# Moving the expert-output stores from the Pool queue to the Activation queue, with new ordering before the token gather and a reordered weighting step in the expert loop

A Trainium2 kernel in raw Bass, reviewed for correctness before it was run.

## The reference

~~~python
import jax, jax.numpy as jnp
from jax import lax
import numpy as np
D_MODEL = 1024
BATCH = 1
SEQ = 1024
DEPTH = 1
CTX_LEN = 256
GRID_W = 64
MIX_WIDTH = D_MODEL
POOL_WIDTH = MIX_WIDTH // 2
POOL_GROUPS = 4
POOL_GROUP_W = POOL_WIDTH // POOL_GROUPS
POOL_WINDOWS = (2, 4, 8, 16)
GLA_WIDTH = MIX_WIDTH - POOL_WIDTH
GLA_HEADS = 4
GLA_DV = GLA_WIDTH // GLA_HEADS
GLA_DK = GLA_DV // 2
GLA_QK = GLA_HEADS * GLA_DK
GATE_RANK = 16
GATE_NORM = 16.0
CHUNK = 32
N_EXPERTS = 16
N_GROUPS = 4
EXPERTS_PER_GROUP = N_EXPERTS // N_GROUPS
TOP_K = 2
D_EXPERT = D_MODEL // 2
MOE_BLOCK = 128
N_MOD = 6
EPS = 1e-6
IN_SPLITS = (POOL_WIDTH, POOL_WIDTH + GLA_QK, POOL_WIDTH + 2 * GLA_QK,
             POOL_WIDTH + 2 * GLA_QK + GLA_WIDTH, POOL_WIDTH + 2 * GLA_QK + 2 * GLA_WIDTH)
IN_WIDTH = IN_SPLITS[-1] + 2 * GATE_RANK
kernel_name = "hybrid_pool_gla_moe_prefix_dit"
def _rmsnorm(x, gain):
    xf = x.astype(jnp.float32)
    y = xf * lax.rsqrt(jnp.mean(xf * xf, axis=-1, keepdims=True) + EPS)
    return (y * gain.astype(jnp.float32)).astype(x.dtype)
def _modulation(cvec, w_mod, b_mod):
    return jnp.split(jax.nn.silu(cvec) @ w_mod + b_mod, N_MOD, axis=-1)
def _box_mean(u, axis, w):
    L = u.shape[axis]
    idx = np.arange(L)
    lo = np.clip(idx - w // 2, 0, L)
    hi = np.clip(idx + w - w // 2, 0, L)
    pad = [(0, 0)] * u.ndim
    pad[axis] = (1, 0)
    cs = jnp.pad(jnp.cumsum(u, axis=axis), pad)
    total = jnp.take(cs, hi, axis=axis) - jnp.take(cs, lo, axis=axis)
    cnt = (hi - lo).astype(np.float32).reshape((L,) + (1,) * (u.ndim - axis - 1))
    return total / cnt
def _pool_mixer(u, w_pool, pool_scale, grid):
    B, L, _ = u.shape
    uf = u.astype(jnp.float32)
    if grid:
        rows = L // GRID_W
        ug = uf.reshape(B, rows, GRID_W, POOL_GROUPS, POOL_GROUP_W)
        means = [_box_mean(_box_mean(ug[..., g, :], 1, w), 2, w) for g, w in enumerate(POOL_WINDOWS)]
    else:
        ug = uf.reshape(B, L, POOL_GROUPS, POOL_GROUP_W)
        means = [_box_mean(ug[..., g, :], 1, w) for g, w in enumerate(POOL_WINDOWS)]
    pooled = jnp.stack(means, axis=-2).reshape(B, L, POOL_GROUPS, POOL_GROUP_W) \
        - uf.reshape(B, L, POOL_GROUPS, POOL_GROUP_W)
    mixed = jnp.einsum('blgc,gcd->blgd', pooled, w_pool)
    return (mixed.reshape(B, L, POOL_WIDTH) * pool_scale).astype(u.dtype)
def _split_proj(p, w_gk2, b_gk):
    B, L, _ = p.shape
    u, q, k, v, g, r = jnp.split(p, IN_SPLITS, axis=-1)
    heads = lambda t, d: t.reshape(B, L, GLA_HEADS, d).transpose(0, 2, 1, 3)
    q = heads(q, GLA_DK) * (GLA_DK ** -0.5)
    k = heads(k, GLA_DK)
    v = heads(v, GLA_DV)
    r = r.reshape(B, L, 2, GATE_RANK)
    logit = jnp.einsum('blnr,nrk->nblk', r, w_gk2) + b_gk[:, None, None, :]
    lg = jax.nn.log_sigmoid(logit.astype(jnp.float32)) / GATE_NORM
    lg = lg.reshape(2, B, L, GLA_HEADS, GLA_DK).transpose(0, 1, 3, 2, 4)
    return u, q, k, v, g, lg
def _gla_chunked(q, k, v, lg, s0):
    B, H, L, dk = q.shape
    dv = v.shape[-1]
    n = L // CHUNK
    q = q.reshape(B, H, n, CHUNK, dk)
    k = k.reshape(B, H, n, CHUNK, dk)
    v = v.reshape(B, H, n, CHUNK, dv)
    b = jnp.cumsum(lg.reshape(B, H, n, CHUNK, dk), axis=3)
    b_last = b[:, :, :, -1:, :]
    mask = np.tril(np.ones((CHUNK, CHUNK), dtype=bool))[:, :, None]
    decay = jnp.exp(jnp.where(mask, b[..., :, None, :] - b[..., None, :, :], -jnp.inf))
    scores = jnp.einsum('bhnid,bhnjd,bhnijd->bhnij', q, k, decay)
    o_intra = jnp.einsum('bhnij,bhnje->bhnie', scores, v)
    kv = jnp.einsum('bhncd,bhnce->bhnde', k * jnp.exp(b_last - b), v)
    chunk_decay = jnp.exp(b_last[:, :, :, 0, :])
    def step(S, inp):
        a, kvn = inp
        return a[..., None] * S + kvn, S
    s_final, s_prev = lax.scan(step, s0, (jnp.moveaxis(chunk_decay, 2, 0), jnp.moveaxis(kv, 2, 0)))
    s_prev = jnp.moveaxis(s_prev, 0, 2)
    o_inter = jnp.einsum('bhncd,bhnde->bhnce', q * jnp.exp(b), s_prev)
    return (o_intra + o_inter).reshape(B, H, L, dv), s_final
def _mix_out(u, o, g, grid, w_pool, pool_scale, gla_gain, w_out):
    B, L, _ = u.shape
    pool = _pool_mixer(u, w_pool, pool_scale, grid)
    o = _rmsnorm(o, gla_gain).transpose(0, 2, 1, 3).reshape(B, L, GLA_WIDTH)
    gla = (o * jax.nn.silu(g)).astype(u.dtype)
    return jnp.concatenate([pool, gla], axis=-1) @ w_out
def _mixer(hx, hc, w_in, w_gk2, b_gk, w_pool, pool_scale, gla_gain, w_out, need_ctx):
    ux, qx, kx, vx, gx, lgx = _split_proj(hx @ w_in, w_gk2, b_gk)
    uc, qc, kc, vc, gc, lgc = _split_proj(hc @ w_in, w_gk2, b_gk)
    B = hx.shape[0]
    zero = jnp.zeros((B, GLA_HEADS, GLA_DK, GLA_DV), jnp.float32)
    flip = lambda t: jnp.flip(t, axis=2)
    oc_f, s_f = _gla_chunked(qc, kc, vc, lgc[0], zero)
    ox_f, _ = _gla_chunked(qx, kx, vx, lgx[0], s_f)
    oc_b, s_b = _gla_chunked(flip(qc), flip(kc), flip(vc), flip(lgc[1]), zero)
    ox_b, _ = _gla_chunked(flip(qx), flip(kx), flip(vx), flip(lgx[1]), s_b)
    yx = _mix_out(ux, ox_f + flip(ox_b), gx, True, w_pool, pool_scale, gla_gain, w_out)
    yc = _mix_out(uc, oc_f + flip(oc_b), gc, False, w_pool, pool_scale, gla_gain, w_out) if need_ctx else None
    return yx, yc
def _moe(xf, w_router, router_bias, w1, w3, w2):
    T, D = xf.shape
    s = jax.nn.sigmoid((xf @ w_router).astype(jnp.float32))
    sb = (s + router_bias).reshape(T, N_GROUPS, EXPERTS_PER_GROUP)
    group_score = lax.top_k(sb, 2)[0].sum(-1)
    gsel = jnp.argmax(group_score, axis=-1)
    in_group = jnp.take_along_axis(sb, gsel[:, None, None], axis=1)[:, 0]
    _, loc = lax.top_k(in_group, TOP_K)
    eidx = gsel[:, None] * EXPERTS_PER_GROUP + loc
    wts = jnp.take_along_axis(s, eidx, axis=1)
    wts = wts / jnp.sum(wts, axis=-1, keepdims=True)
    flat_e = eidx.reshape(-1)
    order = jnp.argsort(flat_e)
    se = flat_e[order]
    tok = order // TOP_K
    counts = jnp.bincount(flat_e, length=N_EXPERTS)
    padded = (counts + MOE_BLOCK - 1) // MOE_BLOCK * MOE_BLOCK
    start = jnp.cumsum(counts) - counts
    pend = jnp.cumsum(padded)
    pstart = pend - padded
    dest = pstart[se] + (jnp.arange(T * TOP_K) - start[se])
    n_blocks = (T * TOP_K + N_EXPERTS * (MOE_BLOCK - 1) + MOE_BLOCK - 1) // MOE_BLOCK
    xb = jnp.zeros((n_blocks * MOE_BLOCK, D), xf.dtype).at[dest].set(xf[tok])
    block_e = jnp.clip(jnp.searchsorted(pend, jnp.arange(n_blocks) * MOE_BLOCK, side='right'), 0, N_EXPERTS - 1)
    def expert_block(args):
        xblk, e = args
        return (jax.nn.silu(xblk @ w1[e]) * (xblk @ w3[e])) @ w2[e]
    yb = lax.map(expert_block, (xb.reshape(n_blocks, MOE_BLOCK, D), block_e)).reshape(-1, D)
    y = (yb[dest] * wts.reshape(-1)[order][:, None]).astype(xf.dtype)
    return jnp.zeros_like(xf).at[tok].add(y)
def setup_inputs(seed: int = 0) -> dict:
    key = jax.random.key(seed)
    ks = jax.random.split(key, 22)
    nrm = lambda kk, shape, scale: scale * jax.random.normal(kk, shape, jnp.float32)
    return {
        "x": nrm(ks[0], (BATCH, SEQ, D_MODEL), 1.0),
        "c": nrm(ks[1], (BATCH, D_MODEL), 1.0),
        "ctx": nrm(ks[2], (BATCH, CTX_LEN, D_MODEL), 1.0),
        "c_ctx": nrm(ks[3], (D_MODEL,), 1.0),
        "w_mod": nrm(ks[4], (DEPTH, D_MODEL, N_MOD * D_MODEL), 0.5 * D_MODEL ** -0.5),
        "b_mod": nrm(ks[5], (DEPTH, N_MOD * D_MODEL), 0.02),
        "norm1": 1.0 + nrm(ks[6], (DEPTH, D_MODEL), 0.05),
        "norm2": 1.0 + nrm(ks[7], (DEPTH, D_MODEL), 0.05),
        "w_in": nrm(ks[8], (DEPTH, D_MODEL, IN_WIDTH), D_MODEL ** -0.5),
        "w_gk2": nrm(ks[9], (DEPTH, 2, GATE_RANK, GLA_QK), GATE_RANK ** -0.5),
        "b_gk": nrm(ks[10], (DEPTH, 2, GLA_QK), 0.5),
        "w_pool": nrm(ks[11], (DEPTH, POOL_GROUPS, POOL_GROUP_W, POOL_GROUP_W), POOL_GROUP_W ** -0.5),
        "pool_scale": 1.0 + nrm(ks[12], (DEPTH, POOL_WIDTH), 0.1),
        "gla_gain": 1.0 + nrm(ks[13], (DEPTH, GLA_DV), 0.05),
        "w_out": nrm(ks[14], (DEPTH, MIX_WIDTH, D_MODEL), MIX_WIDTH ** -0.5),
        "w_router": nrm(ks[15], (D_MODEL, N_EXPERTS), D_MODEL ** -0.5),
        "router_bias": nrm(ks[16], (N_EXPERTS,), 0.01),
        "w1": nrm(ks[17], (DEPTH, N_EXPERTS, D_MODEL, D_EXPERT), D_MODEL ** -0.5),
        "w3": nrm(ks[18], (DEPTH, N_EXPERTS, D_MODEL, D_EXPERT), D_MODEL ** -0.5),
        "w2": nrm(ks[19], (DEPTH, N_EXPERTS, D_EXPERT, D_MODEL), D_EXPERT ** -0.5),
        "norm_f": 1.0 + nrm(ks[20], (D_MODEL,), 0.05),
    }
def reference(x, c, ctx, c_ctx, w_mod, b_mod, norm1, norm2, w_in, w_gk2, b_gk, w_pool, pool_scale,
              gla_gain, w_out, w_router, router_bias, w1, w3, w2, norm_f):
    B, S, D = x.shape
    for l in range(DEPTH):
        keep_ctx = l < DEPTH - 1
        sx1, cx1, gx1, sx2, cx2, gx2 = [m[:, None, :] for m in _modulation(c, w_mod[l], b_mod[l])]
        sc1, cc1, gc1, sc2, cc2, gc2 = _modulation(c_ctx, w_mod[l], b_mod[l])
        hx = _rmsnorm(x, norm1[l]) * (1.0 + cx1) + sx1
        hc = _rmsnorm(ctx, norm1[l]) * (1.0 + cc1) + sc1
        yx, yc = _mixer(hx, hc, w_in[l], w_gk2[l], b_gk[l], w_pool[l], pool_scale[l], gla_gain[l], w_out[l],
                        keep_ctx)
        x = x + gx1 * yx
        hx = _rmsnorm(x, norm2[l]) * (1.0 + cx2) + sx2
        if keep_ctx:
            ctx = ctx + gc1 * yc
            hc = _rmsnorm(ctx, norm2[l]) * (1.0 + cc2) + sc2
            tokens = jnp.concatenate([hx.reshape(-1, D), hc.reshape(-1, D)], axis=0)
            out = _moe(tokens, w_router, router_bias, w1[l], w3[l], w2[l])
            x = x + gx2 * out[:B * S].reshape(x.shape)
            ctx = ctx + gc2 * out[B * S:].reshape(ctx.shape)
        else:
            x = x + gx2 * _moe(hx.reshape(-1, D), w_router, router_bias, w1[l], w3[l], w2[l]).reshape(x.shape)
    return _rmsnorm(x, norm_f)
_drawn_inputs = setup_inputs
def setup_inputs(seed=0):
    import zlib
    import numpy as np
    out = dict(_drawn_inputs(seed))
    spreads = {}
    factors = {'ctx': 4.025, 'c_ctx': 4.714, 'gla_gain': 3.256}
    for name, (base, spread) in spreads.items():
        noise = np.random.default_rng([zlib.crc32(name.encode()), seed]).standard_normal(out[name].shape)
        drawn = base * np.exp(spread * noise) if base else spread * noise
        out[name] = __import__('jax').numpy.asarray(drawn.astype(out[name].dtype))
    for name, factor in factors.items():
        out[name] = (out[name] * factor).astype(out[name].dtype)
    return out
~~~

## The kernel before

This version failed with a data race:

~~~text
RaceCondition: Single-core race (core 0)
READ(hx_rows) without proper synchronization with prior op WRITE(hx_rows) that updates hx2_stored0 to 64, but this READ only waited on hx2_stored0 >= 48. Both are SDMA packets (numbered per (queue, engine) ring, over the whole run, in the order their producers registered them): prior is packets on HWDGE queue of Activation (qActDynamicHW) engines 0,1,2,3,4,5,6,7,8,9,10,11,12,13,14,15 (#48 on engine 0); current is packet #27 on SWDGE queue 0 (qPoolDynamic) engine 0: different DMA queues, and nothing but a waited semaphore orders packets across queues. Remedy: wait the earlier DMA's semaphore be [cut]
Prior Instruction I-1171 : ACT DMACopy wait:S[hx2_ready]>=7 out=[dt.float32@hx_rows_set+786432:[[1024, 128], [1, 1024]]] in=[dt.float32@arena_set+23552:[[49152, 128], [1, 1024]]] queue=qActDynamicHW mode=Copy oob_is_err=True cce_op=AluOpType.bypass single_packet=False ant_dge_precooked=True  update:S[hx2_stored0]+=16
Current Instruction I-499 :  PL DMACopy out=[dt.float32@arena_set+45056:[[49152, 128], [1, 1024]]] in=[dt.float32@hx_rows_set:[[1024, 1024], [1, 1024]], dt.int32@block_tok_set:[[1, 128], [1, 1]], R[Pool_last_index_497]] queue=qPoolDynamic mode=Copy oob_is_err=True cce_op=AluOpType.bypass single_packet=False ant_dge_precooked=False  update:S[gathered]+=16
~~~

Parts that the change does not touch are left out, as marked.

~~~python
from contextlib import ExitStack
import numpy as np
import concourse.bass as bass
from concourse import mybir
F32 = mybir.dt.float32
I32 = mybir.dt.int32
F32R = mybir.dt.float32r
ALU = mybir.AluOpType
ACT = mybir.ActivationFunctionType
AX = mybir.AxisListType
P = 128
D = 1024
KC = D // P
NX = 8
NCT = 2
NT = NX + NCT
N_MOD = 6
EPS = 1e-6
GRID_W = 64
GRID_H = NX * P // GRID_W
WINDOWS = (2, 4, 8, 16)
NG = len(WINDOWS)
HALF = 512
HEADS = 4
DV = 128
DK = 64
QK = HEADS * DK
RANK2 = 32
GATE_NORM = 16.0
COL_U, COL_Q, COL_V, COL_G, COL_R = 0, HALF, HALF + 2 * QK, 2 * HALF + 2 * QK, 3 * HALF + 2 * QK
MID = P // 2
NE = 16
NGR = 4
MAXB = 31
NB = MAXB + 1
UNIT = KC * HALF
BIG = 1.0e30
# ... lines 38 to 45 left out
def hybrid_block(nc, x, c, ctx_in, c_ctx, w_mod, b_mod, norm1, norm2, w_in, w_gk2, b_gk, w_pool,
                 pool_scale, gla_gain, w_out, w_router, router_bias, w1, w3, w2, norm_f, inv_counts, out):
    with ExitStack() as stack:
        def sb(name, shape, dt=F32):
            return stack.enter_context(nc.sbuf_tensor(name, shape, dt))
        def sem(name):
            return stack.enter_context(nc.semaphore(name))
        ARENA = 49152
        with nc.sbuf_tensor("arena", [P, ARENA], F32) as arena:
# ... lines 55 to 58 left out
        RING = 2
        LATE, SPARE = RING, RING + 1
        O_HX = RING * UNIT
        O_S = O_HX + KC * NT * P
# ... lines 63 to 65 left out
        O_F = O_S + NX * HALF
        O_Q = O_F + 4096
        qdec = at(O_Q, "p (t d a i) -> p t d a i", NX * HALF, t=NX, d=2, a=2)
        O_K = O_Q + NX * HALF
        kdec = at(O_K, "p (t d a i) -> p t d a i", NT * HALF, t=NT, d=2, a=2)
        O_V = O_K + NT * HALF
        vals = at(O_V, "p (t n) -> p t n", NT * HALF, t=NT)
        O_G = O_V + NT * HALF
        gate = at(O_G, "p (t n) -> p t n", NX * HALF, t=NX)
        O_U = O_G + NX * HALF
# ... lines 76 to 101 left out
        PLACES = 4
# ... lines 103 to 114 left out
        O_E = O_U
# ... lines 116 to 121 left out
        hsil = at(O_E + D + HALF, None, HALF)
        ysb = at(O_E + 2 * D, "p (s n) -> p s n", 2 * D, s=2)
        YS = 4
        y1 = at(O_Q, "p (s n) -> p s n", YS * D, s=YS)
        y2 = at(O_Q + YS * D, "p (s n) -> p s n", YS * D, s=YS)
        fin = at(4 * D, "p (s n) -> p s n", 2 * D, s=2)
        sqf = at(6 * D, None, D)
        nfb = at(7 * D, None, D)
        ident = sb("ident", [P, P])
        mask = sb("mask", [P, 2, P])
        tri = sb("tri", [P, 2, P + 1])
        midc = sb("midc", [P, 2])
        small = sb("small", [P, 85])
        ktok = sb("ktok", [P, 2, 2, P])
        sqg = ktok[:, :, :, :].rearrange("p h a n -> p h (a n)")
        rlT = sb("rlT", [NE, P])
        logit = sb("logit", [P, NX, NE])
        silu_c = sb("silu_c", [P, KC, 2])
        mod = sb("mod", [P, 2, KC, 2])
        a1 = sb("a1", [P, KC, 2])
        stat = sb("stat", [P, 4 * NT + 8])
        expo = sb("expo", [P, 4])
        dec1 = sb("dec1", [P, NT, 2, 2])
        dec2 = sb("dec2", [P, NT, 2, 2])
        dec = sb("dec", [P, NT, 2, 2])
        state = sb("state", [P, 2, 2, DV])
        bmod_row = ktok[0:1].rearrange("p h a n -> p (h a n)")
        norm2_row = state[0:1].rearrange("p d a n -> p (d a n)")
        ost = sb("ost", [P, 12])
        wp = sb("wp", [P, NG, P])
        icnt = sb("icnt", [P, NG, GRID_H + GRID_W])
        w_rt = sb("w_rt", [P, KC, NE])
        bias_b = sb("bias_b", [P, NE])
        ps = stack.enter_context(nc.psum_tensor("ps", [P, 8, 512], F32))
        hx_dram = nc.dram_tensor("hx_rows", [NX * P, D], F32).ap()
        x_dram = nc.dram_tensor("x_rows", [NX * P, D], F32).ap()
        y_dram = nc.dram_tensor("y_rows", [NB * P, D], F32).ap()
        m_dram = nc.dram_tensor("mod_rows_dram", [8, HALF], F32).ap()
        names = """consts small_loaded small_turned small_ready silu_ready mod_used mod_row mod_turned mod_added mod_ready
            macc_ready mrow_done mrow_ready m_chain n2_loaded bmod_loaded mrow_stored bcast_loaded g2_loaded nf_loaded
            ss_ready pow_ready scaled turned hx_a hx_v
            rw_loaded gk_loaded r_done rT_ready lg_done lg_min lg_exp lg_ln sp_ready cum_done cum_read
            proj_done ev_a ev_v pool_w_loaded
            kt_done kt_ready kv_done state_step state_saved s_chain
            sc_done sc_masked s_summed o_done osq_ready oss_ready opow_ready on_ready og_ready ot_done mixg_ready
            box_chain pooled mixp_done mixp_ready
            y_done gated x2_ready ss2_ready pow2_ready hx2_ready hx2_turned hx2T_ready logit_done rl_ready rl_turned rl_out sig_ready
            r_chain route_ready rank_done slots_done table_ready
            tok_ready tok_seen high_seen split_seen load_seen gathered x_turned xh_ready xT_ready l1a_half l1a l1b l1c silu_done hid_a hid_b hta htb
            hTh_a hTh_b hT_a hT_b
            l2_half l2_done y_out y_filled x2_stored x2_back y_ready
            fin_add fss_ready fpow_ready fout_ready""".split()
        S = {n: sem(n) for n in names}
        row_loaded = [sem(f"row_loaded{t}") for t in range(NT)]
        ring_loaded = [sem(f"ring_loaded{i}") for i in range(RING + 2)]
        hx2_stored, y_stored, stored = (
            [sem(f"{n}{i}") for i in range(2)]
            for n in ("hx2_stored", "y_stored", "stored"))
        fin_loaded = [sem(f"fin_loaded{i}") for i in range(YS)]
        w_loaded, w_high, w_split = ([sem(f"{n}_{w}") for w in ("w1", "w3", "w2")] for n in ("w_loaded", "w_high", "w_split"))
        def half_of(j, unit, k):
            if j == 1:
                return unit.rearrange("p (k n) -> p k n", k=KC)[:, :, k * 256:(k + 1) * 256]
            return unit[:, k * (UNIT // 2):(k + 1) * (UNIT // 2)]
        def link(eng, chain, ins):
            name, count = chain
            count[0] += 1
            ins.then_inc(S[name], 1)
            eng.wait_ge(S[name], count[0])
        wmod_v = w_mod[0].rearrange("(k p) n -> p k n", p=P)
        win_v = w_in[0].rearrange("(k p) n -> p k n", p=P)
        wout_v = w_out[0].rearrange("(k p) n -> p k n", p=P)
        units = ([(("mod", 0), 0), (("mod", 1), 1), (("mod", 2), LATE), (("mod", 3), SPARE), (("v", 0), 0), (("u", 0), 1)]
                 + [(("mod", j), LATE) for j in range(4, 9)] + [(("qk", 0), 0)] + [(("mod", j), LATE) for j in range(9, 12)]
                 + [(("g", 0), 1), (("out", 0), 0), (("out", 1), 1)])
        unit_slot = dict(units)
        unit_turn = {u: [v for v, at_slot in units if at_slot == slot].index(u) for u, slot in units}
        def unit_src(u):
            kind, j = u
            if kind == "mod":
                return wmod_v[:, :, j * HALF:(j + 1) * HALF]
            if kind == "out":
                return wout_v[:, :, j * HALF:(j + 1) * HALF]
            col = {"v": COL_V, "qk": COL_Q, "g": COL_G, "u": COL_U}[kind]
            return win_v[:, :, col:col + HALF]
        def unit_used(u):
            if u[0] == "mod" and u[1] < 4:
                return S["mod_used"], u[1] + 1
            if u[0] == "mod":
                return S["macc_ready"], u[1] - 3
            last = {"v": ("v", NT - 1), "qk": ("q", 1, 1), "g": ("g", NX - 1), "u": ("u", NG - 1, 1)}[u[0]]
            return S["proj_done"], group_no[last] + 1
        def unit_ready(eng, u):
            eng.wait_ge(ring_loaded[unit_slot[u]], 16 * (unit_turn[u] + 1))
            return ring[unit_slot[u]]
        EARLY = 7
# ... lines 218 to 221 left out
        PB = 4
# ... lines 223 to 240 left out
        NTE = NX * NE
# ... lines 242 to 268 left out
        T_E, T_PLACE, T_NEW, T_NB = 0, NB, 4 * NB, 5 * NB
        block = stack.enter_context(nc.Block())
        @block.sync
        def _(sp):
# ... lines 273 to 286 left out
            def load_expert(e, turn, first=False):
                for j, w in enumerate((w1, w3, w2)):
# ... lines 289 to 291 left out
                    elif first and n == 2:
                        sp.wait_ge(S["y_filled"], 16 * 2 * NX)
                        sp.wait_ge(S["x2_stored"], 16 * NX)
                        sp.wait_ge(S["hx2_ready"], NX)
                    elif not (first and n == 3):
                        sp.wait_ge(w_split[(j + 2) % 3], 2 * e - (2 if j == 0 else 0))
                        sp.sem_inc(S["split_seen"], 1)
                    if not (first and turn == 0):
                        sp.wait_ge(w_loaded[j], 16 * e)
                    k = KC if j < 2 else 4
                    sp.dma_start(raw[:, (n % PLACES) * UNIT:][:, 0:UNIT].rearrange("p (k n) -> p k n", k=k),
                                 w[0, bass.ds(e, 1)].rearrange("o (k p) n -> p (o k) n", p=P)).then_inc(w_loaded[j], 16)
            for e in range(PLACES):
                load_expert(e, e, first=True)
            with sp.Fori(1, NE // PLACES) as group:
                for turn in range(PLACES):
                    load_expert(group * PLACES + turn, turn)
            for done in w_split:
                sp.wait_ge(done, 2 * NE)
            sp.dma_start(x2, x_dram.rearrange("(t p) n -> p t n", p=P)).then_inc(S["x2_back"], 16)
            for t in range(NX):
                sp.wait_ge(S["fout_ready"], t + 1)
                sp.dma_start(out[0, t * P:(t + 1) * P, :], fin[:, t % 2, :]).then_inc(stored[t % 2], 16)
            for par in range(2):
                sp.wait_ge(stored[par], 16 * NX // 2)
        @block.gpsimd
        def _(pool):
# ... lines 319 to 344 left out
                               pattern=[[1, P]], channel_multiplier=-1))
            link(pool, cc, pool.memset(midc[0:MID, 0:1], -1.0 / GATE_NORM))
            link(pool, cc, pool.memset(midc[MID:P, 1:2], -1.0 / GATE_NORM))
            for d in range(2):
                link(pool, cc, pool.tensor_scalar(tri[:, d, 0:P], tri[:, d, 0:P], midc[:, d:d + 1], None, ALU.subtract))
                link(pool, cc, pool.tensor_copy(tri[:, d, P:P + 1], midc[:, d:d + 1]))
            for d in range(2):
                pool.dma_start(w_gk[16 * d:16 * d + 16, d, :], w_gk2[0, d]).then_inc(S["gk_loaded"], 16)
            pool.dma_start(w_gk[32:33, :, :], b_gk).then_inc(S["gk_loaded"], 16)
            pool.dma_start(w_r[:, :, :], win_v[:, :, COL_R:COL_R + RANK2]).then_inc(S["rw_loaded"], 16)
            pool.dma_start(wp[:, :, :], w_pool[0].rearrange("g c n -> c g n")).then_inc(S["pool_w_loaded"], 16)
            pool.dma_start(icnt[:, :, :].rearrange("p g n -> p (g n)"),
                           inv_counts.partition_broadcast(P)).then_inc(S["pool_w_loaded"], 16)
            pool.dma_start(w_rt[:, :, :], w_router.rearrange("(k p) e -> p k e", p=P)).then_inc(S["pool_w_loaded"], 16)
            pool.dma_start(bias_b[:, :], router_bias.rearrange("(o e) -> o e", o=1).partition_broadcast(P))\
                .then_inc(S["pool_w_loaded"], 16)
            for t in range(NT):
                pool.wait_ge(S["ss_ready"], t + 1)
                pool.tensor_scalar(stat[:, NT + t:NT + t + 1], stat[:, t:t + 1], 1.0 / D, EPS, ALU.mult, ALU.add)\
                    .then_inc(S["box_chain"], 1)
                pool.wait_ge(S["box_chain"], t + 1)
                pool.tensor_tensor(stat[:, 2 * NT + t:2 * NT + t + 1], stat[:, NT + t:NT + t + 1], expo[:, 0:1], ALU.pow)\
                    .then_inc(S["pow_ready"], 1)
                pool.wait_ge(S["pow_ready"], t + 1)
            for i in range(8):
                pool.dma_start(bmod_row, b_mod[:, (4 + i) * HALF:(5 + i) * HALF]).then_inc(S["bmod_loaded"], 16)
                if i in (4, 5):
                    pool.dma_start(norm2_row, norm2[:, (i - 4) * HALF:(i - 3) * HALF]).then_inc(S["n2_loaded"], 16)
                pool.wait_ge(S["mrow_ready"], i + 1)
                pool.dma_start(m_dram[i:i + 1, :], mrow).then_inc(S["mrow_stored"], 16)
            bc = ("box_chain", [NT])
            for t in range(NX + 1):
                if t < NX:
                    pool.wait_ge(S["oss_ready"], t + 1)
                    link(pool, bc, pool.tensor_scalar(ost[:, 4:8], ost[:, 0:4], 1.0 / DV, EPS, ALU.mult, ALU.add))
                    pool.tensor_tensor(ost[:, 8:12], ost[:, 4:8], expo[:, 0:4], ALU.pow).then_inc(S["opow_ready"], 1)
                    pool.wait_ge(S["opow_ready"], t + 1)
                if t >= 1:
                    u = t - 1
                    pool.wait_ge(S["ss2_ready"], u + 1)
                    link(pool, bc, pool.tensor_scalar(stat[:, NT + u:NT + u + 1], stat[:, u:u + 1], 1.0 / D, EPS, ALU.mult, ALU.add))
                    pool.tensor_tensor(stat[:, 2 * NT + u:2 * NT + u + 1], stat[:, NT + u:NT + u + 1], expo[:, 0:1], ALU.pow)\
                        .then_inc(S["pow2_ready"], 1)
                    pool.wait_ge(S["pow2_ready"], u + 1)
            pool.wait_ge(S["table_ready"], 1)
            nb = pool.value_load(tabs[0:1, T_NB:T_NB + 1], min_val=1, max_val=MAXB)
            def gather(b):
                pool.tensor_copy(block_tok[:, :], slot_tok[:, bass.ds(b, 1)]).then_inc(S["tok_ready"], 1)
                pool.wait_ge(S["tok_ready"], b + 1)
                pool.sem_inc(S["tok_seen"], 1)
                pool.indirect_dma_start(out=xg, out_offset=None, in_=hx_dram,
                                        in_offset=bass.IndirectOffsetOnAxis(ap=block_tok[:, :], axis=0))\
                    .then_inc(S["gathered"], 16)
            gather(0)
            pool.wait_ge(S["x_turned"], 1)
            gather(1)
            pool.wait_ge(S["y_filled"], 16 * 2 * NX)
            for par in range(2):
                pool.sem_inc(y_stored[par], 16)
            with pool.Fori(0, NB // 2) as pair:
                i = pair * 2
                for s in range(2):
                    with pool.If(i + s < nb):
                        b = i + s
                        with pool.If(b + 1 < nb):
                            pool.wait_ge(S["x_turned"], b + 2)
                            gather(b + 2)
                        pool.wait_ge(S["y_ready"], 2 * i + (2 * s + 4))
                        pool.sem_inc(S["y_out"], 1)
                        pool.dma_start(y_dram[bass.ds(b * P, P), :], ysb[:, s, :]).then_inc(y_stored[s], 16)
                    with pool.Else():
                        pool.sem_inc(y_stored[s], 16)
            for par in range(2):
                pool.wait_ge(y_stored[par], 16 * NB // 2 + 16)
            def gather_results(t):
                if t >= YS:
                    pool.wait_ge(S["fin_add"], 2 * (t - YS + 1))
                for k, buf in enumerate((y1, y2)):
                    pool.indirect_dma_start(out=buf[:, t % YS, :], out_offset=None, in_=y_dram,
                                            in_offset=bass.IndirectOffsetOnAxis(ap=desti[:, k, t:t + 1], axis=0))\
                        .then_inc(fin_loaded[t % YS], 16)
            for t in range(YS):
                gather_results(t)
            for t in range(NX):
                pool.wait_ge(S["fss_ready"], t + 1)
                link(pool, bc, pool.tensor_scalar(stat[:, NT + t:NT + t + 1], stat[:, t:t + 1], 1.0 / D, EPS, ALU.mult, ALU.add))
                pool.tensor_tensor(stat[:, 2 * NT + t:2 * NT + t + 1], stat[:, NT + t:NT + t + 1], expo[:, 0:1], ALU.pow)\
                    .then_inc(S["fpow_ready"], 1)
                pool.wait_ge(S["fpow_ready"], t + 1)
                if t + YS < NX:
                    gather_results(t + YS)
        @block.scalar
        def _(act):
            def row_src(t):
                return x[0, t * P:(t + 1) * P, :] if t < NX else ctx_in[0, (t - NX) * P:(t - NX + 1) * P, :]
            act.wait_ge(S["small_ready"], 1)
            act.activation(silu_c[:, :, :], small[:, 0:16].rearrange("p (w k) -> p k w", w=2), ACT.Silu)\
                .then_inc(S["silu_ready"], 1)
            act.wait_ge(ring_loaded[1], 16)
            for t in range(NT):
                act.dma_start(rows[:, t, :], row_src(t)).then_inc(row_loaded[t], 16)
            def square(t):
                act.wait_ge(row_loaded[t], 16)
                act.activation(sq0, rows[:, t, :], ACT.Square, accum_out=stat[:, t:t + 1])\
                    .then_inc(S["ss_ready"], 1)
                act.wait_ge(S["ss_ready"], t + 1)
            for t in range(EARLY):
                square(t)
            for j in range(4):
                act.wait_ge(S["mod_used"], j + 1)
                act.activation(mod_rows[:, j * HALF:(j + 1) * HALF], ps[0:2, 4 + j, :], ACT.Copy).then_inc(S["mod_row"], 1)
            for t in range(NT):
                if t + EARLY < NT:
                    square(t + EARLY)
                if t == 0:
                    act.wait_ge(S["mod_ready"], 2)
# ... lines 461 to 531 left out
            for t in range(NX + 2):
# ... lines 533 to 538 left out
                if t >= 2:
                    act.wait_ge(S["hx2_ready"], u + 1)
                    act.dma_start(hx_dram[u * P:(u + 1) * P, :], hx2[:, u % 2, :]).then_inc(hx2_stored[u % 2], 16)
                    turned_out(u, 0)
                if t < NX:
# ... lines 544 to 549 left out
                if t >= 2:
                    turned_out(u, 1)
                if t < NX:
                    act.wait_ge(S["ot_done"], t + 1)
                    act.activation(gate[:, t, :], ps[:, 4, :], ACT.Copy, scale=small[:, 84:85]).then_inc(S["mixg_ready"], 1)
                if 1 <= t <= NX:
                    w = t - 1
                    act.wait_ge(S["x2_ready"], 2 * (w + 1))
                    if w >= 2:
                        act.wait_ge(hx2_stored[w % 2], 16 * (w // 2))
                    act.activation(hx2[:, w % 2, :], x2[:, w, :], ACT.Square, accum_out=stat[:, w:w + 1]).then_inc(S["ss2_ready"], 1)
                    for blk in (NE + w, NE + NX + w):
                        act.dma_start(y_dram[blk * P:(blk + 1) * P, :], x2[:, w, :]).then_inc(S["y_filled"], 16)
                    act.dma_start(x_dram[w * P:(w + 1) * P, :], x2[:, w, :]).then_inc(S["x2_stored"], 16)
                if t >= 2:
                    act.wait_ge(S["logit_done"], u + 1)
                    act.activation(rlT[:, :], ps[0:NE, 7, 0:P], ACT.Copy).then_inc(S["rl_ready"], 1)
            logits_out(NX - 1)
            act.wait_ge(S["rl_out"], NX)
            act.activation(rt["s"], logit[:, :, :], ACT.Sigmoid).then_inc(S["sig_ready"], 1)
            act.dma_start(g2b, m_dram[6:8, :].rearrange("(o k) p -> o (k p)", o=1).partition_broadcast(P))\
                .then_inc(S["g2_loaded"], 16)
            def high(j, base, k):
                act.activation(half_of(j, w_hi[j][:, :], k), half_of(j, raw[:, bass.ds(base, UNIT)], k), ACT.Copy).then_inc(w_high[j], 1)
            for j in range(3):
                act.wait_ge(w_loaded[j], 16)
                for k in range(2):
                    high(j, j * UNIT, k)
            act.wait_ge(S["table_ready"], 1)
            nb = act.value_load(tabs[0:1, T_NB:T_NB + 1], min_val=1, max_val=MAXB)
            def turn_out(b):
                act.wait_ge(S["x_turned"], b + 1)
                act.activation(xTh[:, :], ps[:, 0:2, :].rearrange("p h n -> p (h n)"), ACT.Copy).then_inc(S["xh_ready"], 1)
            def gate_up(b):
                act.wait_ge(S["l1a"], b + 1)
                act.activation(hsil, ps[:, 2, :], ACT.Silu).then_inc(S["silu_done"], 1)
            def hidden_high(b, k):
                act.wait_ge(S["htb" if k else "hta"], b + 1)
                act.activation(hTh[:, k * 256:(k + 1) * 256], ps[:, 5, k * 256:(k + 1) * 256], ACT.Copy)\
                    .then_inc(S["hTh_b" if k else "hTh_a"], 1)
            def arrived(j, e):
                act.wait_ge(w_loaded[j], 16 * e + 32)
                act.sem_inc(S["load_seen"], 1)
            turn_out(0)
            with act.Fori(0, NB // 2) as pair:
                i = pair * 2
                for s in range(2):
                    with act.If(i + s < nb):
                        b = i + s
                        e, new, *place = (act.value_load(tabs[0:1, bass.ds(b + at_, 1)], min_val=0, max_val=most)
                                          for at_, most in [(T_E, NE - 1), (T_NEW, 1)] + [(T_PLACE + j * NB, PLACES - 1) for j in range(3)])
                        with act.If(new > 0):
                            arrived(0, e)
                            act.wait_ge(S["l1a_half"], b + 1)
                            act.sem_inc(S["load_seen"], 1)
                            high(0, place[0] * UNIT, 0)
                            gate_up(b)
                            high(0, place[0] * UNIT, 1)
                            arrived(1, e)
                            act.wait_ge(S["l1b"], b + 1)
                            act.sem_inc(S["load_seen"], 1)
                            high(1, place[1] * UNIT, 0)
                            hidden_high(b, 0)
                            act.wait_ge(S["l1c"], b + 1)
                            act.sem_inc(S["load_seen"], 1)
                            high(1, place[1] * UNIT, 1)
                            turn_out(b + 1)
                            hidden_high(b, 1)
                            arrived(2, e)
                            act.wait_ge(S["l2_half"], b + 1)
                            act.sem_inc(S["load_seen"], 1)
                            high(2, place[2] * UNIT, 0)
                            act.wait_ge(S["l2_done"], b + 1)
                            act.sem_inc(S["load_seen"], 1)
                            high(2, place[2] * UNIT, 1)
                        with act.Else():
                            gate_up(b)
                            hidden_high(b, 0)
                            act.wait_ge(S["l1c"], b + 1)
                            turn_out(b + 1)
                            hidden_high(b, 1)
            for par in range(2):
                act.wait_ge(y_stored[par], 16 * NB // 2 + 16)
            act.dma_start(nfb, norm_f.rearrange("(o n) -> o n", o=1).partition_broadcast(P)).then_inc(S["nf_loaded"], 16)
            for t in range(NX):
                act.wait_ge(S["fin_add"], 2 * (t + 1))
                if t >= 1:
                    act.wait_ge(S["fss_ready"], t)
                act.activation(sqf, x2[:, t, :], ACT.Square, accum_out=stat[:, t:t + 1]).then_inc(S["fss_ready"], 1)
        @block.vector
        def _(dve):
            dve.wait_ge(S["small_turned"], 1)
            dve.tensor_copy(small[:, :], ps[:, 7, 0:85]).then_inc(S["small_ready"], 1)
            def scale_rows(t):
                dve.wait_ge(S["pow_ready"], t + 1)
                dve.tensor_scalar(rows[:, t, :], rows[:, t, :], stat[:, 2 * NT + t:2 * NT + t + 1], None, ALU.mult)\
                    .then_inc(S["scaled"], 1)
            for t in range(EARLY):
                scale_rows(t)
            dve.wait_ge(S["mod_turned"], 1)
            b_cols = small[:, 32:80].rearrange("p (s k) -> p s k", s=N_MOD)
            for w in range(2):
                dve.tensor_tensor(mod[:, 0:2, :, w], ps[:, 4, 0:32].rearrange("p (s k w) -> p s k w", s=2, w=2)[:, :, :, w],
                                  b_cols[:, 0:2, :], ALU.add).then_inc(S["mod_added"], 1)
            dve.wait_ge(S["mod_added"], 2)
            for w in range(2):
                dve.scalar_tensor_tensor(out=a1[:, :, w], in0=mod[:, 1, :, w], scalar=1.0, in1=small[:, 16:24],
                                         op0=ALU.add, op1=ALU.mult).then_inc(S["mod_ready"], 1)
            dve.wait_ge(S["mod_ready"], 2)
            for t in range(NT):
                if t + EARLY < NT:
                    scale_rows(t + EARLY)
                which = 0 if t < NX else 1
                dve.wait_ge(S["turned"], t + 1)
                for k in range(4):
                    ins = dve.tensor_scalar(hxT[:, k, t * P:(t + 1) * P], ps[:, 2 * (t % 2), k * P:(k + 1) * P],
                                            a1[:, k, which:which + 1], mod[:, 0, k, which:which + 1], ALU.mult, ALU.add)
                ins.then_inc(S["hx_v"], 1)
            for g, (t0, n) in enumerate(tok_groups):
                dve.wait_ge(S["r_done"], g + 1)
                dve.tensor_copy(rT[0:32, t0 * P:(t0 + n) * P], ps[0:32, 5 + g, 0:n * P]).then_inc(S["rT_ready"], 1)
            sc = ("s_chain", [0])
            mc = ("m_chain", [0])
            def late_sum(i):
                w = unit_ready(dve, ("mod", 4 + i))
                for k in range(KC):
# ... lines 676 to 816 left out
            for t in range(NX + 1):
# ... lines 818 to 827 left out
                if t >= 1:
# ... lines 829 to 831 left out
                    if u >= 2:
                        dve.wait_ge(hx2_stored[u % 2], 16 * (u // 2))
                        dve.wait_ge(S["hx2_turned"], 2 * (u - 1))
                    residual(u, 0)
# ... lines 836 to 855 left out
            R = rt
# ... lines 857 to 863 left out
            G = R["sbias"].rearrange("p t (g j) -> p (t g) j", j=4)
# ... lines 865 to 888 left out
            for src, dst, sh in (("sel", "pre", 1), ("pre", "pre2", 2), ("pre2", "pre", 4)):
                v(dve.tensor_tensor(R[dst][:, 4:, :], R[src][:, 4:, :], R[src][:, 4 - sh:4 + NX - sh, :], ALU.add))
            dve.sem_inc(S["route_ready"], 1)
            for k, oh in enumerate(("oh1", "oh2")):
                v(dve.tensor_tensor(R["eq"], R["s"], R[oh], ALU.mult))
# ... lines 894 to 956 left out
            def low(j, base, e, k):
                dve.wait_ge(w_high[j], 2 * e + (k + 1))
                dve.sem_inc(S["high_seen"], 1)
                dve.tensor_tensor(half_of(j, w_lo[j][:, :], k), half_of(j, raw[:, bass.ds(base, UNIT)], k),
                                  half_of(j, w_hi[j][:, :], k).bitcast(F32), ALU.subtract).then_inc(w_split[j], 1)
            def hidden(b, k):
                if k == 0:
                    dve.wait_ge(S["silu_done"], b + 1)
                dve.wait_ge(S["l1c" if k else "l1b"], b + 1)
                dve.tensor_tensor(hid[:, k * 256:(k + 1) * 256], hsil[:, k * 256:(k + 1) * 256], ps[:, 3 + k, 0:256], ALU.mult)\
                    .then_inc(S["hid_b" if k else "hid_a"], 1)
            def hidden_low(b, k):
                cols = slice(k * 256, (k + 1) * 256)
                dve.wait_ge(S["hTh_b" if k else "hTh_a"], b + 1)
                dve.tensor_tensor(hTl[:, cols], ps[:, 5, cols], hTh[:, cols].bitcast(F32), ALU.subtract)\
                    .then_inc(S["hT_b" if k else "hT_a"], 1)
            def weigh(b, s, pair):
                dve.wait_ge(S["l2_done"], b + 1)
                dve.wait_ge(y_stored[s], 16 * pair + 16)
                for h in range(2):
                    cols = slice(h * HALF, (h + 1) * HALF)
                    dve.scalar_tensor_tensor(out=ysb[:, s, cols], in0=ps[:, 6 + h, :], scalar=slot_w[:, bass.ds(b, 1)],
                                             in1=g2b[:, cols], op0=ALU.mult, op1=ALU.mult).then_inc(S["y_ready"], 1)
            for par in range(2):
                dve.wait_ge(hx2_stored[par], 16 * NX // 2)
            low(1, UNIT, 0, 0)
            low(1, UNIT, 0, 1)
            turn_out(0)
            dve.wait_ge(S["g2_loaded"], 16)
            low(2, 2 * UNIT, 0, 0)
            low(2, 2 * UNIT, 0, 1)
            with dve.Fori(0, NB // 2) as pair:
                i = pair * 2
                for s in range(2):
                    with dve.If(i + s < nb):
                        b = i + s
                        e, new, *place = (dve.value_load(tabs[0:1, bass.ds(b + at_, 1)], min_val=0, max_val=most)
                                          for at_, most in [(T_E, NE - 1), (T_NEW, 1)] + [(T_PLACE + j * NB, PLACES - 1) for j in range(3)])
                        with dve.If(new > 0):
                            low(0, place[0] * UNIT, e + 1, 0)
                            hidden(b, 0)
                            low(0, place[0] * UNIT, e + 1, 1)
                            hidden_low(b, 0)
                            hidden(b, 1)
                            low(1, place[1] * UNIT, e + 1, 0)
                            hidden_low(b, 1)
                            turn_out(b + 1)
                            low(1, place[1] * UNIT, e + 1, 1)
                            low(2, place[2] * UNIT, e + 1, 0)
                            weigh(b, s, pair)
                            low(2, place[2] * UNIT, e + 1, 1)
                        with dve.Else():
                            hidden(b, 0)
                            hidden_low(b, 0)
                            hidden(b, 1)
                            hidden_low(b, 1)
                            turn_out(b + 1)
                            weigh(b, s, pair)
            for t in range(NX + 1):
                if t < NX:
                    dve.wait_ge(fin_loaded[t % YS], 32 * (t // YS + 1))
                    if t == 0:
                        dve.wait_ge(S["x2_back"], 16)
                    for k, buf in enumerate((y1, y2)):
                        dve.tensor_tensor(x2[:, t, :], x2[:, t, :], buf[:, t % YS, :], ALU.add).then_inc(S["fin_add"], 1)
                        dve.wait_ge(S["fin_add"], 2 * t + k + 1)
                if t >= 1:
                    u = t - 1
                    dve.wait_ge(S["fpow_ready"], u + 1)
                    if u == 0:
                        dve.wait_ge(S["nf_loaded"], 16)
                    if u >= 2:
                        dve.wait_ge(stored[u % 2], 16 * (u // 2))
                    dve.scalar_tensor_tensor(out=fin[:, u % 2, :], in0=x2[:, u, :], scalar=stat[:, 2 * NT + u:2 * NT + u + 1],
                                             in1=nfb, op0=ALU.mult, op1=ALU.mult).then_inc(S["fout_ready"], 1)
        @block.tensor
        def _(pe):
            pe.wait_ge(S["small_loaded"], 16 * 7)
            pe.wait_ge(S["consts"], 2)
            pe.transpose(ps[:, 7, 0:85], small_rows[:, :], ident[0:85, 0:85]).then_inc(S["small_turned"], 1)
            def turn_rows(t):
                pe.wait_ge(S["scaled"], t + 1)
                if t >= 2:
                    pe.wait_ge(S["hx_a"], t - 1)
                    pe.wait_ge(S["hx_v"], t - 1)
                for k in range(KC):
                    ins = pe.transpose(ps[:, 2 * (t % 2) + k // 4, (k % 4) * P:(k % 4 + 1) * P],
                                       rows[:, t, k * P:(k + 1) * P], ident[:, :])
                ins.then_inc(S["turned"], 1)
            def modulation(j):
                w = unit_ready(pe, ("mod", j))
                if j == 3:
                    pe.wait_ge(S["small_ready"], 1)
                for k in range(KC):
# ... lines 1051 to 1267 left out
            nb = pe.value_load(tabs[0:1, T_NB:T_NB + 1], min_val=1, max_val=MAXB)
            pe.sem_inc(S["y_ready"], 2)
            def turn_block(b):
                pe.wait_ge(S["gathered"], 16 * b + 16)
# ... lines 1272 to 1278 left out
            turn_block(0)
            with pe.Fori(0, NB // 2) as pair:
                i = pair * 2
                for s in range(2):
                    with pe.If(i + s < nb):
                        b = i + s
                        e = pe.value_load(tabs[0:1, bass.ds(b + T_E, 1)], min_val=0, max_val=NE - 1)
                        x_parts, h_parts = (xTh, xTl), (hTh, hTl)
                        pe.wait_ge(S["xT_ready"], b + 1)
# ... lines 1288 to 1309 left out
                        pe.wait_ge(S["hT_a"], b + 1)
                        pe.wait_ge(S["y_ready"], 2 * i + (2 * s + 2))
                        for k in range(4):
                            if k % 2 == 0:
# ... lines 1314 to 1320 left out
                            if k == 1:
                                ins.then_inc(S["l2_half"], 1)
                            if k == 0:
                                pe.wait_ge(S["hid_b"], b + 1)
                                for m in range(2):
                                    h_ins = pe.transpose(ps[:, 5, (2 + m) * P:(3 + m) * P], hid[:, (2 + m) * P:(3 + m) * P], ident[:, :])
                                h_ins.then_inc(S["htb"], 1)
                        ins.then_inc(S["l2_done"], 1)
_INS = ["x", "c", "ctx", "c_ctx", "w_mod", "b_mod", "norm1", "norm2", "w_in", "w_gk2", "b_gk", "w_pool",
        "pool_scale", "gla_gain", "w_out", "w_router", "router_bias", "w1", "w3", "w2", "norm_f"]
_OUT = (1, NX * P, D)
def kernel(**inputs):
# ... lines 1333 to 1339 left out
    for name, a in values:
        arrays[f"in_{name}_dram"] = a
        args.append(nc.dram_tensor(f"in_{name}_dram", a.shape, _mybir.dt.from_np(a.dtype), kind="ExternalInput").ap())
    args.append(nc.dram_tensor("out_dram", _OUT, F32, kind="ExternalOutput").ap())
# ... lines 1344 to 1347 left out
~~~

## The change

The token gather on Pool now waits until every row tile of the normalised activations has reached DRAM, which closes the reported race on `hx_rows`. The per-block stores of `ysb` into `y_rows` move from Pool's queue to Activation's, so Pool only gathers ahead. Activation takes over the `y_filled` wait, the initial credit on `y_stored` and the credits for unused blocks. On the vector engine `weigh` now runs before both `w2` low-part splits, so a block's result is ready to store earlier.

~~~diff
--- before.py
+++ after.py
@@ -168,9 +168,9 @@
             y_done gated x2_ready ss2_ready pow2_ready hx2_ready hx2_turned hx2T_ready logit_done rl_ready rl_turned rl_out sig_ready
             r_chain route_ready rank_done slots_done table_ready
             tok_ready tok_seen high_seen split_seen load_seen gathered x_turned xh_ready xT_ready l1a_half l1a l1b l1c silu_done hid_a hid_b hta htb
             hTh_a hTh_b hT_a hT_b
-            l2_half l2_done y_out y_filled x2_stored x2_back y_ready
+            l2_half l2_done y_filled x2_stored x2_back y_ready
             fin_add fss_ready fpow_ready fout_ready""".split()
         S = {n: sem(n) for n in names}
         row_loaded = [sem(f"row_loaded{t}") for t in range(NT)]
         ring_loaded = [sem(f"ring_loaded{i}") for i in range(RING + 2)]
@@ -385,8 +385,10 @@
                     link(pool, bc, pool.tensor_scalar(stat[:, NT + u:NT + u + 1], stat[:, u:u + 1], 1.0 / D, EPS, ALU.mult, ALU.add))
                     pool.tensor_tensor(stat[:, 2 * NT + u:2 * NT + u + 1], stat[:, NT + u:NT + u + 1], expo[:, 0:1], ALU.pow)\
                         .then_inc(S["pow2_ready"], 1)
                     pool.wait_ge(S["pow2_ready"], u + 1)
+            for par in range(2):
+                pool.wait_ge(hx2_stored[par], 16 * NX // 2)
             pool.wait_ge(S["table_ready"], 1)
             nb = pool.value_load(tabs[0:1, T_NB:T_NB + 1], min_val=1, max_val=MAXB)
             def gather(b):
                 pool.tensor_copy(block_tok[:, :], slot_tok[:, bass.ds(b, 1)]).then_inc(S["tok_ready"], 1)
@@ -397,24 +399,16 @@
                     .then_inc(S["gathered"], 16)
             gather(0)
             pool.wait_ge(S["x_turned"], 1)
             gather(1)
-            pool.wait_ge(S["y_filled"], 16 * 2 * NX)
-            for par in range(2):
-                pool.sem_inc(y_stored[par], 16)
             with pool.Fori(0, NB // 2) as pair:
                 i = pair * 2
                 for s in range(2):
                     with pool.If(i + s < nb):
                         b = i + s
                         with pool.If(b + 1 < nb):
                             pool.wait_ge(S["x_turned"], b + 2)
                             gather(b + 2)
-                        pool.wait_ge(S["y_ready"], 2 * i + (2 * s + 4))
-                        pool.sem_inc(S["y_out"], 1)
-                        pool.dma_start(y_dram[bass.ds(b * P, P), :], ysb[:, s, :]).then_inc(y_stored[s], 16)
-                    with pool.Else():
-                        pool.sem_inc(y_stored[s], 16)
             for par in range(2):
                 pool.wait_ge(y_stored[par], 16 * NB // 2 + 16)
             def gather_results(t):
                 if t >= YS:
@@ -590,8 +584,11 @@
             def arrived(j, e):
                 act.wait_ge(w_loaded[j], 16 * e + 32)
                 act.sem_inc(S["load_seen"], 1)
             turn_out(0)
+            act.wait_ge(S["y_filled"], 16 * 2 * NX)
+            for par in range(2):
+                act.sem_inc(y_stored[par], 16)
             with act.Fori(0, NB // 2) as pair:
                 i = pair * 2
                 for s in range(2):
                     with act.If(i + s < nb):
@@ -627,8 +624,12 @@
                             hidden_high(b, 0)
                             act.wait_ge(S["l1c"], b + 1)
                             turn_out(b + 1)
                             hidden_high(b, 1)
+                        act.wait_ge(S["y_ready"], 2 * i + (2 * s + 4))
+                        act.dma_start(y_dram[bass.ds(b * P, P), :], ysb[:, s, :]).then_inc(y_stored[s], 16)
+                    with act.Else():
+                        act.sem_inc(y_stored[s], 16)
             for par in range(2):
                 act.wait_ge(y_stored[par], 16 * NB // 2 + 16)
             act.dma_start(nfb, norm_f.rearrange("(o n) -> o n", o=1).partition_broadcast(P)).then_inc(S["nf_loaded"], 16)
             for t in range(NX):
@@ -1001,10 +1002,10 @@
                             low(1, place[1] * UNIT, e + 1, 0)
                             hidden_low(b, 1)
                             turn_out(b + 1)
                             low(1, place[1] * UNIT, e + 1, 1)
+                            weigh(b, s, pair)
                             low(2, place[2] * UNIT, e + 1, 0)
-                            weigh(b, s, pair)
                             low(2, place[2] * UNIT, e + 1, 1)
                         with dve.Else():
                             hidden(b, 0)
                             hidden_low(b, 0)
~~~

## The check

The check is the build for the chip, then a run in the instruction-level simulator with its race detector on. The run must end, and the outputs must be finite and agree with the reference within bounds. The ways it can end:

A. it passes
B. a data race: two accesses to the same memory (SBUF, PSUM or DRAM) that nothing orders, a PSUM bank conflict among them
C. a semaphore race: a wait that different increments can meet, or an increment or clear that is not ordered with a wait and can change what the wait sees
D. deadlock or hang: instructions wait on each other for ever, whether the build finds the cycle, the simulator stops, or the run times out
E. NaN or inf turns up in an output or on the way
F. wrong values: finite, but they differ from the reference by more than the check allows
G. a read of memory that was never written or still holds another tile's data, or an access out of bounds
H. the build refuses the kernel: no space, an operand or instruction that the hardware rules do not allow, or a check of the builder such as low-precision accumulation
I. the chip stops the program with an error

## The review, before the run

**The reported race.** The gather may read any row of `hx_rows`, written by eight Activation DMAs that alternate between two semaphores. Each semaphore receives 4 × 16 = 64. The new `pool.wait_ge(hx2_stored[par], 16 * NX // 2)` asks for 64 on both, ahead of `gather(0)`. Those stores need only `hx2_ready`, and Pool's last contribution to that, `pow2_ready`, comes earlier in its program. There is no cycle, and the race is closed.

**`ysb` and `y_stored`.**
- Activation adds 16 to each parity after `y_filled` reaches 16·2·8 = 256, which is 8 tiles × 2 DMAs × 16.
- Each of the 16 pairs then adds 16 per parity, by DMA or by `act.sem_inc` in the `Else`. The total is 16 + 256 = 272, equal to `16 * NB // 2 + 16` on Pool and Activation.
- `weigh` in pair p waits for `16 * pair + 16`, which is the credit plus p completed stores. The store of pair p follows its own `weigh`, so no later increment can meet that wait early.
- An `Else` credit may overlap an earlier store in flight, but only the waits for the full total remain by then.

**`y_ready`.** PE adds 2 at the start and the vector engine adds 2 per block. Activation waits for 2b+4, which is both halves of block b. PE waits for 2b+2 before it reuses banks 6 and 7. Both are consistent.

**Deadlock.**
- Activation now blocks at the end of block b until `weigh(b)`. Before that point it has issued `turn_out(b + 1)`, both `hidden_high` calls and, in a new-expert block, every `high`.
- `weigh(b)` needs `l2_done` and an older store. It no longer sits behind `low(2, ..., 0)`, and `l2_done` does not depend on the next expert's `w2` split.
- PE needs Pool only for gathers. These continue through index nb and are throttled by `x_turned`.
- Sync's loads for expert e+1 depend on splits of expert e or older, so the later `w2` split does not close a loop.

**Weight buffers.** `low(2, ..., 0)` still waits on `w_high[2]`, which Activation raises after `l2_half`. Running it after `weigh` only delays the write to `w_lo`.

**`y_rows`.** Fills and block stores may hit the same blocks, 16 to 30. Activation waits on `y_filled` before any store. Pool no longer waits on `y_filled`, but it gets that order through `y_stored`. The earlier message shows that order carries through other engines: Pool was credited with `hx2_stored0 >= 48` although it had not waited on that semaphore itself.

**Final gathers into `y1`/`y2`.** These reuse the arena from `O_Q` on, which probably held split weights. The chain is last matmul, `l2_done`, `weigh`, `y_ready`, store, `y_stored`, Pool. Activation's last `xTh` and `hTh` writes are consumed by the vector engine before the last `weigh`, so they are covered too.

**Pool running ahead.** `gather(b + 2)` waits for `x_turned` b+2, so the previous gather has landed and `xg` and `block_tok` are free.

**Build.**
- The `y_out` increment between the register-valued wait and the dynamically addressed DMA is gone. Sync already issues such a pair directly: `sp.wait_ge(w_loaded[j], 16 * e)` followed by a load at `bass.ds(e, 1)`.
- The outer `act.Else()` directly follows its `If`.
- The address reaches at most 31·128 + 128 = 4096 rows, which is in bounds.

**Shapes and numerics.** Shapes, layouts and arithmetic are unchanged. With at least one block per expert, the fills cover the rest of `y_rows`. The routing tables that set this are among the omitted lines.

**Least trust.** The least certain place is the new Activation store at the end of the block, with its dynamic wait and address inside nested branches. After it comes the expert loop generally, which the previous run may never have reached, so an older ordering gap there could still surface.

Chances: A 0.66, B 0.11, C 0.04, D 0.05, E 0.01, F 0.05, G 0.02, H 0.05, I 0.01.

Forecast: A

## The result

The version passed the check. It also gave the right result on a Trainium2 chip.

## Why

The version ended, raised no race and agreed with the reference. The earlier run decides one place. The others are argued from the printed lines.

**`hx_rows` before the gather.** The old message names a store at element offset 786432, which is row 768, so tile 6. It is the fourth store on `hx2_stored[0]` and takes it to 64. Pool held only 48.

That figure fits the waits for reusing `hx2`: `act.wait_ge(hx2_stored[w % 2], 16 * (w // 2))` asks for 48 at w = 6, and the vector engine asks for the same at u = 6. In the printed lines the full count was awaited only on the vector engine, at `dve.wait_ge(hx2_stored[par], 16 * NX // 2)`, and did not reach Pool. The new loop on Pool waits for 64 on both semaphores, four stores of 16 each. Waiting on one parity only would have left half the tiles without that wait.

**`ysb` between `weigh` and the store.** PE adds 2 to `y_ready` at the start and `weigh` adds 2 per block. After block b the count is 2b + 4, which is what Activation asks for in `2 * i + (2 * s + 4)`. With 2b + 2 the store could have gone out on the previous block's count.

In the other direction, `weigh` waits for `16 * pair + 16`: the credit of 16 plus p landed stores. The next store on that parity follows its own `weigh`, so two block stores never share one semaphore in flight. Each parity ends at 16 + 16 × 16 = 272, matching both final waits. Without the `Else` credit, a run with fewer than 32 blocks would have hung there.

**`y_rows`: fills, stores and final gathers.** The fills cover blocks 16 to 31, of which block stores may also write 16 to 30. Activation waits for `y_filled` at 256 before it gives the credit or stores any block. Pool dropped its own wait, but its 272 cannot be met without a credit that follows the fills. Had the stores moved without that wait, the order of fill and store would have rested on Sync, which waits for `y_filled` ahead of what appears to be the first `w2` load (the line that sets `n` is left out), a load that Activation awaits before the loop.

**No circular wait.** In Activation's code the store wait stands after `turn_out(b + 1)`, both `hidden_high` calls and, for a new expert, all six `high` calls. The vector engine reaches `weigh(b)` after `hidden_low(b, 1)`, which waits for `hTh_b` from `hidden_high(b, 1)`. With the store wait ahead of that call, Activation would wait for `weigh`, and the vector engine, held in `hidden_low(b, 1)`, for Activation.

**The moved `weigh`.** It waits for `l2_done` and an older store, neither of which needs the next expert's `low(2, ..., 0)`. That call still waits for `w_high[2]`, raised after `l2_half`, so it is only delayed.

**Not settled.** No run shows the edits one at a time. The old failure calls for the Pool wait. Whether the old placement of the stores, or the old place of `weigh`, would have passed with that wait added is not run. The old order of `weigh` shows no cycle in the printed lines. The routing tables, the vector engine's `turn_out` and much of PE's loop are left out, so for them the pass is the only evidence.

## On a chip

The Trainium2 run gave the right result, but a right result on one run does not prove order: a missing wait can go unnoticed when the earlier DMA happens to land first. The Trainium skill's DMA page ("DMA: Bandwidth & Descriptors") says nothing orders DMAs across the 16 engines and names the completion semaphore as the order an author has. Here that order rests on the counted waits in the code.

## The review in hindsight

The forecast was right. The deciding step was the count for the reported race: "Each semaphore receives 4 × 16 = 64", set against the new Pool waits on both parities. The other steps that mattered were the `y_stored` total of 272, the 2b+4 count of `y_ready`, and the check that Activation had issued everything `weigh(b)` depends on before it blocks.

The dropped `y_filled` wait on Pool was closed properly, by following the credit through Activation. Reading the old message's `>= 48` as order carried from other engines was also sound: it matches the waits at w = 6 and u = 6.

The removal of `y_out` was closed with a printed precedent, Sync's direct wait before a load at a register address, and the build took it. The remaining doubt on A was placed first on the new Activation store at the end of the block, then on older gaps in the loop, which the printed parts could not exclude.

## What to carry to other kernels

When a DMA may read any row of a DRAM tensor that several DMAs wrote, wait on the engine that issues the read for the full count of every semaphore those writes use, or for an increment that another engine gives after such a wait, as the `y_stored` credit does here for `y_filled`. A wait that only guards reuse of a two-slot buffer stops short of the last stores, as the 48 of 64 showed. When stores move to another engine, move their credits, the credits of skipped trips and any wait that guarded the first store, then recount the totals. Place the new blocking wait after everything its producer needs from that engine.
